# A change to a kernel

A Trainium2 kernel in Tile. Each change is traced through the code before it is run; then its result is given, and at the end why.

## The inputs

From the reference program:

~~~python
D_MODEL = 1024
BATCH = 1
SEQ = 2048
DEPTH = 1
N_MIXERS = 2
POOL_EXPAND = 2
D_POOL = POOL_EXPAND * D_MODEL
POOL_WINDOWS = (2, 4, 8, 16)
N_POOL_GROUPS = len(POOL_WINDOWS)
POOL_GROUP = D_POOL // N_POOL_GROUPS
HEAD_DIM = 64
N_HEADS = D_MODEL // HEAD_DIM
N_KV = 4
HPG = N_HEADS // N_KV
D_ATT = N_HEADS * HEAD_DIM
D_KV = N_KV * HEAD_DIM
N_BRANCH = 3
CMP_BLOCK = 32
CMP_STRIDE = 16
CMP_HIDDEN = 4 * HEAD_DIM
SEL_BLOCK = 64
SEL_TOPN = 8
WINDOW = 256
Q_BLOCK = 64
NSA_SPLITS = (D_ATT, D_KV, D_KV, D_KV, D_KV, D_KV, D_KV, D_ATT, N_BRANCH * N_HEADS)
NSA_VALUE_SLOTS = (2, 4, 6)
D_NSA_IN = sum(NSA_SPLITS)
N_POOL_LAYERS = (DEPTH + N_MIXERS - 1) // N_MIXERS
N_NSA_LAYERS = DEPTH // N_MIXERS
DN_ALPHA = (2.0 * DEPTH) ** 0.25
DN_BETA = (8.0 * DEPTH) ** -0.25
LN_EPS = 1e-5
NEG_INF = -1e30
FORCE_SCORE = 1e9
kernel_name = 'hybrid_pool_nsa_deepnorm'
_drawn_inputs = setup_inputs
def setup_inputs(seed: int = 0) -> dict:
    key = jax.random.key(seed)
    k = jax.random.split(key, 16)
    nA, nB = N_POOL_LAYERS, N_NSA_LAYERS
    def nrm(kk, shape, scale):
        return jax.random.normal(kk, shape, jnp.float32) * scale
    pool_col = jnp.asarray(np.concatenate([np.full(D_POOL, DN_BETA), np.ones(D_POOL)]), dtype=jnp.float32)
    nsa_col = jnp.asarray(np.concatenate([np.full(n, DN_BETA if s in NSA_VALUE_SLOTS else 1.0)
                                          for s, n in enumerate(NSA_SPLITS)]), dtype=jnp.float32)
    return {
        'x': nrm(k[0], (BATCH, SEQ, D_MODEL), 1.0),
        'ln_g': 1.0 + nrm(k[1], (DEPTH, D_MODEL), 0.02),
        'ln_b': nrm(k[2], (DEPTH, D_MODEL), 0.02),
        'pool_w_in': nrm(k[3], (nA, D_MODEL, 2 * D_POOL), D_MODEL ** -0.5) * pool_col,
        'pool_w_grp': nrm(k[4], (nA, N_POOL_GROUPS, POOL_GROUP, POOL_GROUP), POOL_GROUP ** -0.5),
        'pool_scale': 1.0 + nrm(k[5], (nA, D_POOL), 0.02),
        'pool_w_out': nrm(k[6], (nA, D_POOL, D_MODEL), D_POOL ** -0.5 * DN_BETA),
        'nsa_w_in': nrm(k[7], (nB, D_MODEL, D_NSA_IN), D_MODEL ** -0.5) * nsa_col,
        'nsa_cmp_pos_k': nrm(k[8], (nB, CMP_BLOCK, HEAD_DIM), 0.02),
        'nsa_cmp_w1_k': nrm(k[9], (nB, CMP_BLOCK * HEAD_DIM, CMP_HIDDEN), (CMP_BLOCK * HEAD_DIM) ** -0.5),
        'nsa_cmp_w2_k': nrm(k[10], (nB, CMP_HIDDEN, HEAD_DIM), CMP_HIDDEN ** -0.5),
        'nsa_cmp_pos_v': nrm(k[11], (nB, CMP_BLOCK, HEAD_DIM), 0.02),
        'nsa_cmp_w1_v': nrm(k[12], (nB, CMP_BLOCK * HEAD_DIM, CMP_HIDDEN), (CMP_BLOCK * HEAD_DIM) ** -0.5),
        'nsa_cmp_w2_v': nrm(k[13], (nB, CMP_HIDDEN, HEAD_DIM), CMP_HIDDEN ** -0.5),
        'nsa_w_out': nrm(k[14], (nB, D_ATT, D_MODEL), D_ATT ** -0.5 * DN_BETA),
    }
def setup_inputs(seed=0):
    import zlib
    import numpy as np
    out = dict(_drawn_inputs(seed))
    spreads = {}
    factors = {'ln_b': 2.781, 'pool_scale': 8.0}
    for name, (base, spread) in spreads.items():
        noise = np.random.default_rng([zlib.crc32(name.encode()), seed]).standard_normal(out[name].shape)
        drawn = base * np.exp(spread * noise) if base else spread * noise
        out[name] = __import__('jax').numpy.asarray(drawn.astype(out[name].dtype))
    for name, factor in factors.items():
        out[name] = (out[name] * factor).astype(out[name].dtype)
    return out
~~~

## The kernel

This version passes the check below.

~~~python
from contextlib import ExitStack
import concourse.bass as bass
import concourse.tile as tile
from concourse import mybir
from concourse._compat import with_exitstack
F32 = mybir.dt.float32
F32R = mybir.dt.float32r
AF = mybir.ActivationFunctionType
OP = mybir.AluOpType
P = 128
S = 2048
D = 1024
DP = 2048
NG = 4
GC = DP // NG
WINDOWS = (2, 4, 8, 16)
ALPHA = 2.0 ** 0.25
EPS = 1e-5
HS = S // 2
KD = D // P
KC = GC // P
NT = DP // P
NP = NT // 2
B = 512
Q = B // 2
OFF = 16
WARM = 19
ORDER = (4, 5, 6, 7, 2, 3, 0, 1)
RIGHT = ((0, "v"), (1, "v"), (4, "z"), (4, "v"), (5, "z"), (5, "v"), (6, "z"), (6, "v"))
W2 = 5
RAW = 6
SCRATCH = 1024
A_SLOT = (0, 1, 6, 2, 3, 4, 5)
class Cell:
    def __init__(self, buf=None):
        self.buf, self.w, self.r = buf, [], []
class Buf:
    def __init__(self, ring, index):
        self.ring, self.index, self.cells, self.users, self.tile = ring, index, {}, [], None
    def __getitem__(self, key):
        if key not in self.cells:
            self.cells[key] = Cell(self)
        return self.cells[key]
class Ring:
    def __init__(self, plan, n, make):
        self.plan, self.n, self.make, self.bufs, self.made = plan, n, make, [], 0
    def take(self, make=None):
        b = Buf(self, len(self.bufs))
        b.make = make or self.make
        b.gate = Op(None, 0, None)
        b.gate.before = [o.gate for o in self.bufs[-1:]]
        if b.index >= self.n:
            b.gate.before += self.bufs[b.index - self.n].users
        b.gate.n = len(self.plan.ops)
        self.plan.ops.append(b.gate)
        self.bufs.append(b)
        return b
class Op:
    def __init__(self, eng, cost, run, size=0):
        self.eng, self.cost, self.run, self.size = eng, cost, run, size
        self.deps, self.succ, self.bufs, self.start, self.before = set(), [], [], None, []
DVE_FIX, DVE_COL = 0.155, 1.04e-3
ACT_FIX, ACT_COL = 0.21, 0.84e-3
MM3 = 0.68
ISSUE = 0.42
RATE = 0.33
LANDING = 2.0
AHEAD = 3.0
SEEN = {"PE": 0.35, "ACT": 0.15, "DVE": 0.15, "POOL": 0.25}
WAIT = 0.15
class Plan:
    def __init__(self):
        self.ops = []
    def add(self, eng, cost, run, R=(), W=(), size=0):
        op = Op(eng, cost, run, size)
        deps = set()
        for c in R:
            deps.update(c.w)
        for c in W:
            deps.update(c.w)
            deps.update(c.r)
        for c in (*R, *W):
            b = c.buf
            if b is not None and b not in op.bufs:
                op.bufs.append(b)
                op.before.append(b.gate)
                if b.index >= b.ring.n:
                    deps.update(b.ring.bufs[b.index - b.ring.n].users)
        for c in R:
            c.r.append(op)
        for c in W:
            c.w, c.r = [op], []
        for b in op.bufs:
            b.users.append(op)
        deps.discard(op)
        op.deps = {d for d in deps if not (d.eng == "PE" and eng == "PE")}
        op.n = len(self.ops)
        self.ops.append(op)
        return op
    def record(self):
        t = 12.0
        for o in self.ops:
            for d in o.deps:
                d.succ.append(o)
            o.then = []
            if o.eng == "PE":
                o.due = t
                t += o.cost
        for o in self.ops:
            for d in o.before:
                d.then.append(o)
            o.then += o.succ
        for o in reversed(self.ops):
            late = min((s.due for s in o.then), default=t + 10 + 1e-3 * o.n)
            if o.eng is None:
                o.due = late
                continue
            gone = LANDING + o.size / RATE / 1e3 if o.size else SEEN[o.eng if isinstance(o.eng, str) else "DVE"]
            late -= o.cost + gone
            o.due = min(o.due, late) if o.eng == "PE" else late
        self.ops = [o for o in self.ops if o.eng is not None]
        engines = ("PE", "ACT", "DVE", "POOL", "SP")
        free = {e: 0.0 for e in engines}
        ready = {e: [] for e in engines}
        pe = [o for o in self.ops if o.eng == "PE"]
        at, bus, done = 0, 0.0, 0
        left = {o: len(o.deps) for o in self.ops}
        est = {o: 0.0 for o in self.ops}
        gone = set()
        for o in self.ops:
            if not o.deps and o.eng != "PE":
                for e in ((o.eng,) if isinstance(o.eng, str) else o.eng):
                    ready[e].append(o)
        def takes(o):
            for b in o.bufs:
                if b.tile is None:
                    for i in range(b.ring.made, b.index + 1):
                        if i >= b.ring.n and any(u.start is None for u in b.ring.bufs[i - b.ring.n].users):
                            return False
            return True
        while done < len(self.ops):
            best = None
            for e in engines:
                if e == "PE":
                    can = [pe[at]] if at < len(pe) and left[pe[at]] == 0 else []
                else:
                    can = ready[e]
                can = [o for o in can if takes(o)]
                if not can:
                    continue
                first = min(max(free[e], est[o], bus - AHEAD if o.size else 0.0) for o in can)
                o = min((o for o in can if est[o] <= first + WAIT), key=lambda o: (o.due, o.n))
                start = max(free[e], est[o])
                if o.size:
                    start = max(start, bus - AHEAD)
                if best is None or start < best[0]:
                    best = (start, e, o)
            assert best is not None, "nothing can run"
            start, e, o = best
            if e == "PE":
                at += 1
            else:
                for r in ((o.eng,) if isinstance(o.eng, str) else o.eng):
                    ready[r].remove(o)
            for b in o.bufs:
                while b.tile is None:
                    r = b.ring
                    r.bufs[r.made].tile = r.bufs[r.made].make()
                    r.made += 1
            if isinstance(o.eng, str):
                o.run()
            else:
                o.run(e)
            free[e] = end = start + o.cost
            o.start = start
            if o.size:
                bus = max(bus, end) + o.size / RATE / 1e3
                end = bus + LANDING
            else:
                end += SEEN[e]
            done += 1
            for s in o.succ:
                est[s] = max(est[s], end)
                left[s] -= 1
                if left[s] == 0 and s.eng != "PE":
                    for r in ((s.eng,) if isinstance(s.eng, str) else s.eng):
                        ready[r].append(s)
        return max(free.values())
@with_exitstack
def pool_mixer_kernel(ctx: ExitStack, tc, x, xT, wuT, wz, wg, scale, wo, ln_g, ln_b, out):
    nc = tc.nc
    plan = Plan()
    const = ctx.enter_context(tc.tile_pool(name="const", bufs=1))
    xp = ctx.enter_context(tc.tile_pool(name="xp", bufs=KD // 2))
    wp = ctx.enter_context(tc.tile_pool(name="wp", bufs=W2))
    rp = ctx.enter_context(tc.tile_pool(name="rp", bufs=RAW))
    zp = ctx.enter_context(tc.tile_pool(name="zp", bufs=2))
    vp = ctx.enter_context(tc.tile_pool(name="vp", bufs=1))
    np_ = ctx.enter_context(tc.tile_pool(name="np", bufs=2))
    sm = ctx.enter_context(tc.tile_pool(name="sm", bufs=4))
    ps = ctx.enter_context(tc.tile_pool(name="ps", bufs=8, space=bass.MemoryType.PSUM))
    dr = ctx.enter_context(tc.tile_pool(name="dr", bufs=1, space=bass.MemoryType.DRAM))
    halo = const.tile([P, NT, OFF], F32, name="halo")
    sc = const.tile([P, NT], F32, name="sc")
    inv = const.tile([P, OFF], F32, name="inv")
    mhalf = const.tile([P, 1], F32, name="mhalf")
    gain = const.tile([P, D], F32, name="gain")
    shift = const.tile([P, D], F32, name="shift")
    wv_d = [dr.tile([P, 2, KD, P], F32, name=f"wv{p}") for p in range(NP)]
    g_d = [[dr.tile([P, 7, B], F32, name=f"g{h}_{p}") for p in range(NP)] for h in range(2)]
    wt_d = [dr.tile([P, 4, B], F32, name=f"wt{k}") for k in range(NP)]
    banks = Ring(plan, 8, lambda: ps.tile([P, B], F32, name="acc"))
    raws = Ring(plan, RAW, lambda: rp.tile([P, 2, B], F32, name="raw"))
    w2s = Ring(plan, W2, lambda: wp.tile([P, 2, 2, B], F32R, name="w2"))
    zr = Ring(plan, 2, lambda: zp.tile([P, 2, HS], F32, name="z"))
    vr = Ring(plan, 1, lambda: vp.tile([P, 2, OFF + HS], F32, name="v"))
    nr = Ring(plan, 2, lambda: np_.tile([P, OFF + HS], F32, name="n"))
    xhs = Ring(plan, KD // 2, lambda: xp.tile([P, 7, B], F32R, name="xh"))
    xls = Ring(plan, KD // 2, lambda: xp.tile([P, 7, B], F32R, name="xl"))
    mvs = Ring(plan, 4, lambda: sm.tile([P, 2], F32, name="mv"))
    rstds = Ring(plan, 4, lambda: sm.tile([P, 1], F32, name="rstd"))
    statss = Ring(plan, 8, lambda: sm.tile([P, 2, 6], F32, name="stats", bufs=8))
    cells = {}
    def cell(*key):
        return cells.setdefault(key, Cell())
    def f32(ap):
        return ap.bitcast(F32)
    def dve(cols, run, R, W):
        return plan.add("DVE", DVE_FIX + DVE_COL * cols, run, R, W)
    def act(cols, run, R, W):
        return plan.add("ACT", ACT_FIX + ACT_COL * cols, run, R, W)
    def dma(kb, run, R, W):
        return plan.add("SP", ISSUE, run, R, W, size=kb)
    def split(cols, hi, lo, src, R, H, L):
        act(cols, lambda: nc.scalar.activation(hi(), src(), AF.Copy), R, H)
        dve(cols, lambda: nc.vector.tensor_sub(lo(), src(), f32(hi())), [*R, *H], L)
    def mm3(o, a, b, first, last, R, W):
        def run():
            (ah, al), (bh, bl), acc = a(), b(), o()
            nc.tensor.matmul(acc, ah, bh, start=first, stop=False, skip_group_check=True)
            nc.tensor.matmul(acc, ah, bl, start=False, stop=False, skip_group_check=True)
            nc.tensor.matmul(acc, al, bh, start=False, stop=last, skip_group_check=True)
        plan.add("PE", MM3, run, R, W)
    def sums(t, a11, a21, a12, a22, cols, C, T):
        dve(cols, lambda: nc.vector.scalar_tensor_tensor(t()[:, 0], a21(), -1.0, a22(), op0=OP.mult, op1=OP.subtract),
            [C[1], C[3]], [T[0]])
        dve(cols, lambda: nc.vector.scalar_tensor_tensor(t()[:, 1], t()[:, 0], -1.0, a11(),
                                                         op0=OP.mult, op1=OP.subtract), [T[0], C[0]], [T[1]])
        dve(cols, lambda: nc.vector.tensor_sub(t()[:, 2], a11(), a21()), [C[0], C[1]], [T[2]])
        dve(cols, lambda: nc.vector.tensor_sub(t()[:, 3], a12(), t()[:, 1]), [C[2], T[1]], [T[3]])
    accs, wgs = {}, {}
    def fold(g, c):
        if c == 0:
            accs[g] = [banks.take() for _ in range(KD)]
        acc = accs[g]
        if c % 2 == 0:
            rg, tg = raws.take(), w2s.take()
            wgs[g] = tg
            r0 = c * P
            fine = g == 0 and c == 0
            for i in range(2):
                dma(256, lambda i=i: nc.sync.dma_start(rg.tile[:, i], wg[g, r0 + i * P:r0 + (i + 1) * P, :]),
                    [], [rg[i]])
                if fine:
                    split(B, lambda i=i: tg.tile[:, 0, i], lambda i=i: tg.tile[:, 1, i], lambda i=i: rg.tile[:, i],
                          [rg[i]], [tg["h", i]], [tg["l", i]])
                if i == 0 and fine:
                    ru, tu = load_u(g, c)
            if not fine:
                split(2 * B, lambda: tg.tile[:, 0], lambda: tg.tile[:, 1], lambda: rg.tile, [rg[0], rg[1]],
                      [tg["h", 0], tg["h", 1]], [tg["l", 0], tg["l", 1]])
                ru, tu = load_u(g, c)
        else:
            ru, tu = load_u(g, c)
        tg, i = wgs[g], c % 2
        for m in range(KD):
            b = m // 4
            cols = slice((m % 4) * P, (m % 4 + 1) * P)
            mm3(lambda m=m: acc[m].tile,
                lambda b=b, cols=cols: (tu.tile[:, 0, b, cols], tu.tile[:, 1, b, cols]),
                lambda: (tg.tile[:, 0, i], tg.tile[:, 1, i]), c == 0, c == KC - 1,
                [tu["h", b], tu["l", b], tg["h", i], tg["l", i]], [acc[m]["d"]])
        if c < KC - 1:
            return
        for half in range(2):
            if g == NG - 1 and half == 1:
                e = vr.take(lambda: vp.tile([P, 2, 2, 4, P], F32, name="v"))
            else:
                e = zr.take(lambda: zp.tile([P, 2, 2, 4, P], F32, name="z"))
            for k in range(4):
                def ev(eng, k=k, e=e, half=half):
                    o = e.tile[:, :, :, k, :]
                    a = acc[half * 4 + k].tile.rearrange("p (q c i) -> p q c i", q=2, c=2)
                    if eng == "ACT":
                        nc.scalar.activation(o, a, AF.Copy)
                    else:
                        nc.vector.tensor_copy(o, a)
                plan.add(("ACT", "DVE"), 0.65, ev, [acc[half * 4 + k]["d"]], [e[k]])
            for q in range(2):
                p = 2 * g + q
                dma(512, lambda q=q, p=p, e=e, half=half: nc.sync.dma_start(wv_d[p][:, :, half * 4:half * 4 + 4, :],
                                                                            e.tile[:, q]),
                    [e[k] for k in range(4)], [cell("wv", p, half)])
    def load_u(g, c):
        ru, tu = raws.take(), w2s.take()
        r = g * GC + c * P
        fine = g == 0 and c == 0
        for b in range(2):
            dma(256, lambda b=b: nc.sync.dma_start(ru.tile[:, b], wuT[r:r + P, b * B:(b + 1) * B]), [], [ru[b]])
            if fine:
                split(B, lambda b=b: tu.tile[:, 0, b], lambda b=b: tu.tile[:, 1, b], lambda b=b: ru.tile[:, b],
                      [ru[b]], [tu["h", b]], [tu["l", b]])
        if not fine:
            split(2 * B, lambda: tu.tile[:, 0], lambda: tu.tile[:, 1], lambda: ru.tile, [ru[0], ru[1]],
                  [tu["h", 0], tu["h", 1]], [tu["l", 0], tu["l", 1]])
        return ru, tu
    xh, xl = {}, {}
    GROUP = (0, 1, 1, 3, 3, 3, 3)
    def x_job(h, k, half):
        ra, rs = nr.take(), nr.take()
        if half == 0:
            xh[h, k], xl[h, k] = xhs.take(), xls.take()
        H, L = xh[h, k], xl[h, k]
        cols = slice(half * Q, (half + 1) * Q)
        def blocks(b):
            return b.tile[:, :4 * Q].rearrange("p (a b) -> p a b", a=4)
        for a in range(2):
            kk = k + a * KD // 2
            src = xT[kk * P:(kk + 1) * P, h * HS:(h + 1) * HS].rearrange("p (a b) -> p a b", a=2)[:, :, cols]
            dma(256, lambda a=a, src=src: nc.sync.dma_start(blocks(ra)[:, 2 * a:2 * a + 2], src), [], [ra[a]])
        C = [ra[0], ra[0], ra[1], ra[1]]
        sums(lambda: blocks(rs), *[lambda i=i: blocks(ra)[:, i] for i in range(4)], Q, C, [rs[i] for i in range(4)])
        for to, frm, n, R in ((0, 0, 1, [ra[0]]), (1, 2, 2, [ra[1]]), (3, 0, 4, [rs[i] for i in range(4)])):
            src = rs if to == 3 else ra
            split(n * Q, lambda to=to, n=n: H.tile[:, to:to + n, cols], lambda to=to, n=n: L.tile[:, to:to + n, cols],
                  lambda src=src, frm=frm, n=n: blocks(src)[:, frm:frm + n], R, [H[to, half]], [L[to, half]])
    zs = {}
    def up(h, p, kind):
        e, o, t1, t2 = (raws.take() for _ in range(4))
        for c, b in enumerate((e, o)):
            if kind == "z":
                dma(512, lambda c=c, b=b: nc.sync.dma_start(b.tile.rearrange("p a b -> p (a b)"), wz[p, c]), [], [b["d"]])
            else:
                dma(512, lambda c=c, b=b: nc.sync.dma_start(b.tile.rearrange("p a b -> p (a b)"),
                                                            wv_d[p][:, c].rearrange("p k i -> p (k i)")),
                    [cell("wv", p, 0), cell("wv", p, 1)], [b["d"]])
        w = [w2s.take() for _ in range(4)]
        def sp(i, src, R, n=2):
            split(n * B, lambda: w[i].tile[:, 0, :n], lambda: w[i].tile[:, 1, :n], src, R, [w[i]["h"]], [w[i]["l"]])
        sp(0, lambda: e.tile, [e["d"]])
        dve(B, lambda: nc.vector.tensor_sub(t1.tile[:, 0], e.tile[:, 0], o.tile[:, 0]), [e["d"], o["d"]], [t1[0]])
        dve(B, lambda: nc.vector.tensor_add(t1.tile[:, 1], o.tile[:, 1], t1.tile[:, 0]), [o["d"], t1[0]], [t1[1]])
        sp(1, lambda: t1.tile, [t1[0], t1[1]])
        dve(B, lambda: nc.vector.tensor_sub(t2.tile[:, 0], o.tile[:, 1], o.tile[:, 0]), [o["d"]], [t2[0]])
        dve(B, lambda: nc.vector.tensor_sub(t2.tile[:, 1], e.tile[:, 1], t1.tile[:, 1]), [e["d"], t1[1]], [t2[1]])
        sp(2, lambda: t2.tile, [t2[0], t2[1]])
        sp(3, lambda: o.tile[:, 1:2], [o["d"]], 1)
        acc = {b: banks.take() for b in "YVX"}
        if kind == "z":
            zs[p] = me = zr.take()
            off = 0
        else:
            me = vr.take()
            off = OFF
            if h == 0:
                plan.add("POOL", 0.2, lambda: nc.gpsimd.memset(me.tile[:, :, :OFF], 0.0), [], [me["o"]])
            else:
                plan.add("POOL", 0.3, lambda: nc.gpsimd.tensor_copy(me.tile[:, :, :OFF], halo[:, 2 * p:2 * p + 2, :]),
                         [cell("halo", p)], [me["o"]])
        fin = AF.Silu if kind == "z" else AF.Copy
        def dest(c, half):
            return me.tile[:, c, off + half * B:off + (half + 1) * B]
        def product(j, b, i, n, start):
            slot = A_SLOT[j - 1]
            for k in range(4):
                cols = slice(k * P, (k + 1) * P)
                H, L = xh[h, k], xl[h, k]
                mm3(lambda: acc[b].tile, lambda cols=cols: (w[i].tile[:, 0, n, cols], w[i].tile[:, 1, n, cols]),
                    lambda H=H, L=L: (H.tile[:, slot], L.tile[:, slot]), start and k == 0, k == 3,
                    [w[i]["h"], w[i]["l"], *[X[GROUP[slot], q] for X in (H, L) for q in range(2)]], [acc[b]["d"]])
        def copy(c, half, b, func=AF.Copy):
            act(B, lambda: nc.scalar.activation(dest(c, half), acc[b].tile, func), [acc[b]["d"]], [me[c, half]])
        def add(c, half, b):
            dve(B, lambda: nc.vector.tensor_add(dest(c, half), dest(c, half), acc[b].tile),
                [acc[b]["d"], me[c, half]], [me[c, half]])
        product(1, "Y", 0, 0, True)
        act(B, lambda: nc.scalar.activation(acc["X"].tile, acc["Y"].tile, AF.Copy), [acc["Y"]["d"]], [acc["X"]["d"]])
        product(5, "V", 1, 0, True)
        copy(1, 1, "V")
        product(6, "X", 1, 1, False)
        copy(1, 0, "X")
        product(2, "Y", 0, 1, False)
        copy(0, 0, "Y", fin)
        product(7, "X", 2, 0, False)
        add(1, 1, "X")
        product(3, "V", 3, 0, False)
        add(1, 0, "V")
        product(4, "X", 2, 1, False)
        copy(0, 1, "X", fin)
        if kind == "z":
            act(2 * B, lambda: nc.scalar.activation(me.tile[:, 1], me.tile[:, 1], fin), [me[1, 0], me[1, 1]],
                [me[1, 0], me[1, 1]])
            return
        win = WINDOWS[p // 2]
        z = zs[p]
        if h == 0:
            plan.add("POOL", 0.3, lambda: nc.gpsimd.tensor_copy(halo[:, 2 * p:2 * p + 2, :], me.tile[:, :, HS:]),
                     [me[0, 1], me[1, 1]], [cell("halo", p)])
        for c in range(2):
            V = [me["o"], me[c, 0], me[c, 1]]
            t = 2 * p + c
            cur = None
            if win == 2:
                cur = n = nr.take()
                dve(HS, lambda n=n, c=c: nc.vector.tensor_sub(n.tile[:, OFF:], me.tile[:, c, OFF - 1:OFF + HS - 1],
                                                              me.tile[:, c, OFF:]), V, [n["d"]])
                if h == 0:
                    dve(1, lambda n=n: nc.vector.memset(n.tile[:, OFF:OFF + 1], 0.0), [n["d"]], [n["d"]])
            else:
                d = 1
                while d < win:
                    n = nr.take()
                    def shifted(n=n, s=cur, d=d, c=c):
                        a = me.tile[:, c] if s is None else s.tile
                        lo = OFF - (win - 2 * d)
                        nc.vector.tensor_add(n.tile[:, lo:], a[:, lo:], a[:, lo - d:OFF + HS - d])
                    dve(HS, shifted, V if cur is None else [cur["d"]], [n["d"]])
                    cur = n
                    d *= 2
                if h == 0:
                    dve(OFF, lambda n=n: nc.vector.scalar_tensor_tensor(
                        n.tile[:, OFF:OFF + win - 1], n.tile[:, OFF:OFF + win - 1], float(win), inv[:, :win - 1],
                        op0=OP.mult, op1=OP.mult), [n["d"], cell("inv")], [n["d"]])
                dve(HS, lambda n=n, c=c: nc.vector.scalar_tensor_tensor(
                    n.tile[:, OFF:], n.tile[:, OFF:], 1.0 / win, me.tile[:, c, OFF:], op0=OP.mult, op1=OP.subtract),
                    [n["d"], *V], [n["d"]])
            dve(HS * 1.04, lambda n=n, c=c, t=t: nc.vector.scalar_tensor_tensor(
                z.tile[:, c], n.tile[:, OFF:], sc[:, t:t + 1], z.tile[:, c], op0=OP.mult, op1=OP.mult),
                [n["d"], cell("sc"), z[c, 0], z[c, 1]], [z[c, 0], z[c, 1]])
        def t():
            return me.tile.rearrange("p a b -> p (a b)")[:, :4 * B].rearrange("p (a b) -> p a b", a=4)
        T = [me["t", i] for i in range(4)]
        for c in T:
            c.r = [u for k in ("o", (0, 0), (0, 1), (1, 0), (1, 1)) for u in (*me[k].r, *me[k].w)]
        sums(t, lambda: z.tile[:, 0, :B], lambda: z.tile[:, 0, B:], lambda: z.tile[:, 1, :B], lambda: z.tile[:, 1, B:],
             B, [z[0, 0], z[0, 1], z[1, 0], z[1, 1]], T)
        dma(256, lambda: nc.sync.dma_start(g_d[h][p][:, 0], z.tile[:, 0, :B]), [z[0, 0]], [cell("g", h, p, 0)])
        dma(512, lambda: nc.sync.dma_start(g_d[h][p][:, 1:3], z.tile[:, 1].rearrange("p (a b) -> p a b", a=2)),
            [z[1, 0], z[1, 1]], [cell("g", h, p, 1), cell("g", h, p, 2)])
        for i in (0, 2):
            dma(512, lambda i=i: nc.sync.dma_start(g_d[h][p][:, 3 + i:5 + i], t()[:, i:i + 2]), [T[i], T[i + 1]],
                [cell("g", h, p, 3 + i), cell("g", h, p, 4 + i)])
    def right_sums(k):
        u, v = raws.take(), raws.take()
        for a, b in enumerate((u, v)):
            r = (2 * k + a) * P
            dma(512, lambda r=r, b=b: nc.sync.dma_start(b.tile, wo[r:r + P, :].rearrange("p (a b) -> p a b", a=2)),
                [], [b[0], b[1]])
        b11, b12, b21, b22 = (lambda: u.tile[:, 0]), (lambda: u.tile[:, 1]), (lambda: v.tile[:, 0]), (lambda: v.tile[:, 1])
        dve(B, lambda: nc.vector.tensor_sub(b11(), b11(), b12()), [u[0], u[1]], [u[0]])
        dve(B, lambda: nc.vector.tensor_sub(b12(), b22(), b12()), [u[1], v[1]], [u[1]])
        dve(B, lambda: nc.vector.tensor_add(b22(), b22(), b11()), [v[1], u[0]], [v[1]])
        dve(B, lambda: nc.vector.tensor_sub(b21(), b21(), b22()), [v[0], v[1]], [v[0]])
        dma(512, lambda: nc.sync.dma_start(wt_d[k][:, 0:2], u.tile), [u[0], u[1]], [cell("wt", k, 0), cell("wt", k, 1)])
        dma(512, lambda: nc.sync.dma_start(wt_d[k][:, 2:4], v.tile), [v[0], v[1]], [cell("wt", k, 2), cell("wt", k, 3)])
    def down(h):
        Z = [banks.take() for _ in range(4)]
        Y = [banks.take() for _ in range(4)]
        places = [zr.take(), zr.take(), vr.take()]
        stats = {(half, m): statss.take() for half in range(2) for m in range(4)}
        def row(half, m):
            if half == 0:
                b = places[m // 2]
                return b, lambda: b.tile[:, m % 2]
            if m < 2:
                b = places[2]
                return b, lambda: b.tile[:, m, :D]
            b = places[1 + m]
            return b, lambda: b.tile[:, :D]
        def load_rows(rows):
            for half, m in rows:
                if half == 1 and m >= 2:
                    places.append(nr.take())
                b, r = row(half, m)
                r0 = h * HS + half * B + m * P
                dma(512, lambda r=r, r0=r0: nc.sync.dma_start(r(), x[r0:r0 + P, :]), [], [b[half, m, 0], b[half, m, 1]])
        def load(j, k, raw):
            even, odd = (wo[(2 * k + a) * P:(2 * k + a + 1) * P, :] for a in range(2))
            one, two = slice(0, B), slice(B, D)
            t = wt_d[k]
            right, R = {1: (even[:, one], []), 2: (odd[:, one], []), 3: (odd[:, two], []),
                        4: (t[:, 2], [cell("wt", k, 2)]), 5: (t[:, 0], [cell("wt", k, 0)]),
                        6: (t[:, 3], [cell("wt", k, 3)]), 7: (t[:, 1], [cell("wt", k, 1)])}[j]
            slot = A_SLOT[j - 1]
            dma(256, lambda: nc.sync.dma_start(raw.tile[:, 0], g_d[h][k][:, slot]), [cell("g", h, k, slot)], [raw[0]])
            dma(256, lambda: nc.sync.dma_start(raw.tile[:, 1], right), R, [raw[1]])
        def step_of(j, k):
            raw, w = raws.take(), w2s.take()
            load(j, k, raw)
            split(2 * B, lambda: w.tile[:, 0], lambda: w.tile[:, 1], lambda: raw.tile, [raw[0], raw[1]], [w["h"]], [w["l"]])
            return (lambda: (w.tile[:, 0, 0], w.tile[:, 1, 0])), (lambda: (w.tile[:, 0, 1], w.tile[:, 1, 1])), [w["h"], w["l"]]
        def spare_step(j, k, b):
            raw = raws.take()
            load(j, k, raw)
            split(2 * B, lambda: b.tile[:, 0:2], lambda: b.tile[:, 2:4], lambda: raw.tile, [raw[0], raw[1]],
                  [b["h"]], [b["l"]])
            return (lambda: (b.tile[:, 0], b.tile[:, 2])), (lambda: (b.tile[:, 1], b.tile[:, 3])), [b["h"], b["l"]]
        def rest_step(j, k, bs):
            raw = raws.take()
            load(j, k, raw)
            for i, b in enumerate(bs):
                split(B, lambda b=b: b.tile[:, 4], lambda b=b: b.tile[:, 5], lambda i=i: raw.tile[:, i], [raw[i]],
                      [b["h2"]], [b["l2"]])
            return ((lambda: (bs[0].tile[:, 4], bs[0].tile[:, 5])), (lambda: (bs[1].tile[:, 4], bs[1].tile[:, 5])),
                    [b[c] for b in bs for c in ("h2", "l2")])
        def mm(bank, ops, m, first, last):
            left, right, R = ops
            cols = slice(m * P, (m + 1) * P)
            mm3(lambda: bank[m].tile, lambda: tuple(a[:, cols] for a in left()), right, first, last, R, [bank[m]["d"]])
        def read(j, m):
            half, n = {1: (0, 0), 2: (0, 0), 6: (0, 1), 5: (1, 1), 7: (1, 1), 3: (0, 1), 4: (1, 0)}[j]
            bank = (Z if j in (2, 5, 3) else Y)[m]
            b, r = row(half, m)
            c = b[half, m, n]
            cols = slice(n * B, (n + 1) * B)
            if j in (1, 6, 5, 4):
                dve(B, lambda: nc.vector.scalar_tensor_tensor(r()[:, cols], r()[:, cols], ALPHA, bank.tile,
                                                              op0=OP.mult, op1=OP.add), [bank["d"], c], [c])
            else:
                dve(B, lambda: nc.vector.tensor_add(r()[:, cols], r()[:, cols], bank.tile), [bank["d"], c], [c])
            if j in (2, 7, 3, 4):
                st = stats[half, m]
                dve(B, lambda: nc.vector.bn_stats(st.tile[:, n, :], r()[:, cols]), [c], [st[n]])
        def norm(half, m):
            b, r = row(half, m)
            st, mv, rstd = stats[half, m], mvs.take(), rstds.take()
            c = [b[half, m, 0], b[half, m, 1]]
            dve(64, lambda: nc.vector.bn_aggr(mv.tile, st.tile.rearrange("p a b -> p (a b)")), [st[0], st[1]], [mv["d"]])
            dve(1, lambda: nc.vector.tensor_scalar_add(rstd.tile, mv.tile[:, 1:2], EPS), [mv["d"]], [rstd["d"]])
            plan.add("POOL", 1.4, lambda: nc.gpsimd.tensor_tensor(rstd.tile, rstd.tile, mhalf, op=OP.pow),
                     [rstd["d"], cell("mhalf")], [rstd["d"]])
            dve(1.04 * D, lambda: nc.vector.scalar_tensor_tensor(r(), r(), mv.tile[:, 0:1], gain, op0=OP.subtract,
                                                                 op1=OP.mult), [mv["d"], cell("gain"), st[0], st[1], *c], c)
            dve(1.04 * D, lambda: nc.vector.scalar_tensor_tensor(r(), r(), rstd.tile, shift, op0=OP.mult, op1=OP.add),
                [rstd["d"], cell("shift"), *c], c)
            r0 = h * HS + half * B + m * P
            dma(512, lambda: nc.sync.dma_start(out[r0:r0 + P, :], r()), c, [])
        def add_x(m):
            b, r = row(1, m)
            dve(B, lambda: nc.vector.scalar_tensor_tensor(Y[m].tile, r()[:, :B], ALPHA, Y[m].tile, op0=OP.mult,
                                                          op1=OP.add), [Y[m]["d"], b[1, m, 0]], [Y[m]["d"]])
        def last_norm(m, pieces):
            b, r = row(1, m)
            st, mv, rstd = stats[1, m], mvs.take(), rstds.take()
            dve(B, lambda: nc.vector.bn_stats(st.tile[:, 0, :], Y[m].tile), [Y[m]["d"]], [st[0]])
            dve(64, lambda: nc.vector.bn_aggr(mv.tile, st.tile.rearrange("p a b -> p (a b)")), [st[0], st[1]], [mv["d"]])
            dve(1, lambda: nc.vector.tensor_scalar_add(rstd.tile, mv.tile[:, 1:2], EPS), [mv["d"]], [rstd["d"]])
            plan.add("POOL", 1.4, lambda: nc.gpsimd.tensor_tensor(rstd.tile, rstd.tile, mhalf, op=OP.pow),
                     [rstd["d"], cell("mhalf")], [rstd["d"]])
            for n in range(2):
                cols = slice(n * B, (n + 1) * B)
                dve(B, lambda n=n, cols=cols: nc.vector.scalar_tensor_tensor(
                    r()[:, cols], Y[m].tile if n == 0 else r()[:, cols], mv.tile[:, 0:1], gain[:, cols],
                    op0=OP.subtract, op1=OP.mult),
                    [mv["d"], cell("gain"), st[0], st[1], Y[m]["d"], b[1, m, n]], [b[1, m, n]])
            r0 = h * HS + B + m * P
            for lo, hi in pieces:
                cols = slice(lo, hi)
                c = b[1, m, "out", lo]
                c.w = [*b[1, m, 0].w, *b[1, m, 1].w]
                dve(hi - lo, lambda cols=cols: nc.vector.scalar_tensor_tensor(
                    r()[:, cols], r()[:, cols], rstd.tile, shift[:, cols], op0=OP.mult, op1=OP.add),
                    [rstd["d"], cell("shift"), c], [c])
                dma((hi - lo) // 2, lambda cols=cols: nc.sync.dma_start(out[r0:r0 + P, cols], r()[:, cols]), [c], [])
        load_rows([(0, m) for m in range(4)] + [(1, 0), (1, 1)])
        n = 0
        for j in (1, 2, 6, 5, 7) if h == 1 else (1, 2, 6, 5, 7, 3, 4):
            bank = Z if j in (2, 5, 3) else Y
            if j == 5:
                load_rows([(1, 2), (1, 3)])
            for i, k in enumerate(ORDER):
                ops = step_of(j, k)
                for m in range(4):
                    mm(bank, ops, m, i == 0 and j in (1, 2, 5), i == NP - 1)
                n += 1
                if h == 0 and n % 3 == 0 and n // 3 <= 8:
                    x_job(1, (n // 3 - 1) // 2, (n // 3 - 1) % 2)
            for m in range(4):
                read(j, m)
                if j == 3:
                    norm(0, m)
                if j == 4:
                    norm(1, m)
        if h == 0:
            return
        spare = [(xhs if i % 2 == 0 else xls).take() for i in range(8)]
        ops = {}
        for i, k in enumerate(ORDER):
            ops[3, k] = spare_step(3, k, spare[i])
        for i, k in enumerate(ORDER):
            ops[4, k] = rest_step(4, k, spare[2 * i:2 * i + 2]) if i < 4 else step_of(4, k)
        for m in range(4):
            add_x(m)
        for m in range(4):
            for j, bank in ((3, Z), (4, Y)):
                for i, k in enumerate(ORDER):
                    mm(bank, ops[j, k], m, False, i == NP - 1)
                if j == 3:
                    read(j, m)
                    norm(0, m)
                else:
                    last_norm(m, ((0, D),) if m < 3 else ((0, 384), (384, 768), (768, D)))
    def constants():
        nc.vector.memset(mhalf, -0.5)
    plan.add("POOL", 0.3, lambda: nc.gpsimd.iota(inv, pattern=[[1, OFF]], base=1, channel_multiplier=0,
                                                 allow_small_or_imprecise_dtypes=True), [], [cell("inv")])
    dve(OFF, lambda: nc.vector.reciprocal(inv, inv), [cell("inv")], [cell("inv")])
    dve(1, constants, [], [cell("mhalf")])
    for g in range(NG):
        for c in range(KC):
            fold(g, c)
            i = g * KC + c
            if i % 2 == 0:
                x_job(0, i // 4, i // 2 % 2)
    dma(8, lambda: nc.sync.dma_start(sc, scale), [], [cell("sc")])
    dve(4, lambda: nc.vector.tensor_scalar_mul(sc[:, :GC // P], sc[:, :GC // P], 0.5), [cell("sc")], [cell("sc")])
    dma(512, lambda: nc.sync.dma_start(gain, ln_g.to_broadcast([P, D])), [], [cell("gain")])
    dma(512, lambda: nc.sync.dma_start(shift, ln_b.to_broadcast([P, D])), [], [cell("shift")])
    for h in range(2):
        for i, p in enumerate(ORDER):
            for kind in "zv":
                up(h, p, kind)
                if h == 0 and (i, kind) in RIGHT:
                    right_sums(ORDER[RIGHT.index((i, kind))])
        down(h)
    warm = const.tile([P, 2 * P], mybir.dt.bfloat16, name="warm")
    tiny = const.tile([P, 1], F32, name="tiny")
    nc.vector.memset(warm, 0.0)
    nc.vector.memset(tiny, 0.0)
    nc.scalar.activation(tiny, tiny, AF.Silu)
    acc = ps.tile([P, B], F32, name="acc")
    for i in range(WARM):
        nc.tensor.matmul(acc[:, :2 * P], warm[:, :P], warm, start=True, stop=True)
    plan.record()
_OUT = (1, S, D)
def kernel(**inputs):
    import numpy as np
    import concourse.bacc as bacc
    from concourse.bass_utils import run_bass_kernel_spmd
    x = np.asarray(inputs["x"])[0]
    w_in = np.asarray(inputs["pool_w_in"])[0]
    wz = w_in[:, DP:].reshape(KD, P, NP, 2, P).transpose(2, 3, 1, 0, 4).reshape(NP, 2, P, KD * P)
    host = {
        "x": x,
        "xT": x.T,
        "wuT": w_in[:, :DP].T,
        "wz": wz,
        "wg": np.asarray(inputs["pool_w_grp"])[0],
        "scale": np.asarray(inputs["pool_scale"])[0].reshape(NT, P).T,
        "wo": np.asarray(inputs["pool_w_out"])[0],
        "ln_g": np.asarray(inputs["ln_g"])[0:1],
        "ln_b": np.asarray(inputs["ln_b"])[0:1],
    }
    nc = bacc.Bacc("TRN2", target_bir_lowering=False, num_devices=1, dynamic_dma_scratch_size=SCRATCH)
    arrays, args = {}, {}
    for name, a in host.items():
        a = np.ascontiguousarray(a)
        arrays[f"in_{name}"] = a
        args[name] = nc.dram_tensor(f"in_{name}", a.shape, mybir.dt.from_np(a.dtype), kind="ExternalInput").ap()
    out = nc.dram_tensor("out_y", _OUT, F32, kind="ExternalOutput").ap()
    with tile.TileContext(nc) as tc:
        pool_mixer_kernel(tc, **args, out=out.rearrange("b s d -> (b s) d"))
    r = run_bass_kernel_spmd(nc, [arrays], core_ids=[0])
    return r.results[0]["out_y"]
~~~

## The check

Each version is built for the chip and then run in the instruction-level simulator with its race detector on. The run must end, and the outputs must be finite and agree with the reference within bounds. A version can fail by a data race, a semaphore race, a deadlock, NaN or inf, wrong values, a read of memory that it has not written, or a refusal by the build. The simulator fills memory that was never written with NaN and refuses most reads of bytes that still belong to an earlier tile. Tile gives a tile its slot at its first write; tiles of one tag take their slots in the order in which the code first writes them, while other ready work may be reordered; a deadlock over slots is found when the kernel is built. The race detector takes semaphore waits and drains, with what follows from them, as order. Queue order serves between TensorE's matmuls and transposes, except in the row-tile case below; on another engine it does not order a compute instruction's write after an earlier compute instruction's read, whatever the distance. It also counts as data races, when nothing orders them, two engines on one PSUM bank and 32-partition quadrant, reads included; two matmuls from different row tiles of one tiling mode into one bank and quadrant; and two Pool instructions in which different Q7 cores both read or both write the same 16 partitions, the cores being counted from each operand's start partition. A wait on an engine's compute instruction covers its earlier compute instructions. Most reads of SBUF or PSUM bytes last written under another tensor's name are refused, padding included.

## Change 1, to the kernel above

~~~diff
--- before.py
+++ after.py
@@ -241,6 +241,18 @@
             nc.tensor.matmul(acc, ah, bl, start=False, stop=False, skip_group_check=True)
             nc.tensor.matmul(acc, al, bh, start=False, stop=last, skip_group_check=True)
         plan.add("PE", MM3, run, R, W)
+    def mm3_pair(oa, ob, aa, ab, b, swap, first, last, R, W):
+        def run():
+            (bh, bl) = b()
+            both = [(oa(), aa()), (ob(), ab())]
+            for i, (x, y) in enumerate(((0, 0), (0, 1), (1, 0))):
+                for half in range(2):
+                    o, w = both[half ^ swap]
+                    rows = slice(half * P // 2, (half + 1) * P // 2)
+                    nc.tensor.matmul(o, w[x][rows], (bh, bl)[y][rows], start=first and i == 0, stop=last and i == 2,
+                                     skip_group_check=True, tile_position=(half * P // 2, 0))
+        plan.add("PE", MM3, run, R, W)
+    PAIRS = ((0, 2, 0), (1, 3, 0), (0, 2, 1), (1, 3, 1))
     def sums(t, a11, a21, a12, a22, cols, C, T):
         dve(cols, lambda: nc.vector.scalar_tensor_tensor(t()[:, 0], a21(), -1.0, a22(), op0=OP.mult, op1=OP.subtract),
             [C[1], C[3]], [T[0]])
@@ -273,13 +285,13 @@
         else:
             ru, tu = load_u(g, c)
         tg, i = wgs[g], c % 2
-        for m in range(KD):
-            b = m // 4
-            cols = slice((m % 4) * P, (m % 4 + 1) * P)
-            mm3(lambda m=m: acc[m].tile,
-                lambda b=b, cols=cols: (tu.tile[:, 0, b, cols], tu.tile[:, 1, b, cols]),
-                lambda: (tg.tile[:, 0, i], tg.tile[:, 1, i]), c == 0, c == KC - 1,
-                [tu["h", b], tu["l", b], tg["h", i], tg["l", i]], [acc[m]["d"]])
+        for b in range(2):
+            for m, n, swap in PAIRS:
+                left = [lambda b=b, cols=slice(a * P, (a + 1) * P): (tu.tile[:, 0, b, cols], tu.tile[:, 1, b, cols])
+                        for a in (m, n)]
+                mm3_pair(lambda b=b, m=m: acc[4 * b + m].tile, lambda b=b, n=n: acc[4 * b + n].tile, *left,
+                         lambda: (tg.tile[:, 0, i], tg.tile[:, 1, i]), swap, c == 0 and not swap, c == KC - 1 and swap == 1,
+                         [tu["h", b], tu["l", b], tg["h", i], tg["l", i]], [acc[4 * b + m]["d"], acc[4 * b + n]["d"]])
         if c < KC - 1:
             return
         for half in range(2):
@@ -517,6 +529,12 @@
             left, right, R = ops
             cols = slice(m * P, (m + 1) * P)
             mm3(lambda: bank[m].tile, lambda: tuple(a[:, cols] for a in left()), right, first, last, R, [bank[m]["d"]])
+        def mm_rows(bank, ops, first, last):
+            left, right, R = ops
+            for m, n, swap in PAIRS:
+                a, b = (lambda cols=slice(i * P, (i + 1) * P): tuple(t[:, cols] for t in left()) for i in (m, n))
+                mm3_pair(lambda m=m: bank[m].tile, lambda n=n: bank[n].tile, a, b, right, swap, first and not swap,
+                         last and swap == 1, R, [bank[m]["d"], bank[n]["d"]])
         def read(j, m):
             half, n = {1: (0, 0), 2: (0, 0), 6: (0, 1), 5: (1, 1), 7: (1, 1), 3: (0, 1), 4: (1, 0)}[j]
             bank = (Z if j in (2, 5, 3) else Y)[m]
@@ -580,8 +598,7 @@
                 load_rows([(1, 2), (1, 3)])
             for i, k in enumerate(ORDER):
                 ops = step_of(j, k)
-                for m in range(4):
-                    mm(bank, ops, m, i == 0 and j in (1, 2, 5), i == NP - 1)
+                mm_rows(bank, ops, i == 0 and j in (1, 2, 5), i == NP - 1)
                 n += 1
                 if h == 0 and n % 3 == 0 and n // 3 <= 8:
                     x_job(1, (n // 3 - 1) // 2, (n // 3 - 1) % 2)
~~~

### Trace

1. The hunks, in order.
- Hunk 1 adds `mm3_pair` and `PAIRS`. One call issues six matmuls, K = 64 each, alternating `tile_position=(0, 0)` and `(64, 0)`, into two PSUM banks.
- Hunk 2, in `fold`: the eight `mm3` calls per `c` become 2 × 4 `mm3_pair` calls on `acc[4*b+m]`, `acc[4*b+n]`, reading `tu` and `tg` (tag "w2").
- Hunk 3 adds `mm_rows` in `down`, four `mm3_pair` calls on `bank[m]`, `bank[n]`.
- Hunk 4 replaces the four `mm` calls of the main `j` loop of `down` with `mm_rows`. The last loop for `h == 1` keeps `mm`.
- No pool, tile shape, DMA or non-PE instruction changes.

2. Operands. `w[x][rows]` is `tu.tile[:, 0 or 1, b, cols]` cut to partitions 0:64 or 64:128, shape [64, 128], float32r, SBUF. `(bh, bl)[y][rows]` is [64, 512] on the same partitions. The output `o` is a whole `acc` tile, [128, 512] fp32, one bank from partition 0. The Trainium skill, "TensorE: Matmul & The Clock Gate", states that the tile position must match the operands' start partitions, row from SBUF and column from PSUM. For `half = 1`, `rows = slice(64, 128)` and the position is `(64, 0)`; for `half = 0`, `(0, 0)`. Both agree with that rule. Whether float32r is accepted with a 64-row tile, the Trainium skill does not say; this stays a small open risk of refusal.

3. Late binding. `run()` executes in `plan.record()`. In `fold`, `left` binds `b` and `cols` as defaults, the output lambdas bind `b, m` and `b, n`, and `swap`, `first`, `last` are arguments. The default `slice(a * P, ...)` is evaluated inside the comprehension. `tg, i = wgs[g], c % 2` is fixed per `fold` call and `b` as loop variable is not captured free. In `mm_rows`, `a, b = (lambda cols=slice(i * P, ...) ...)` binds per `i`, and `left`, `bank` are fixed per call. Every lambda sees the intended values.

4. Arithmetic, `fold` with g = 0, c = 0, b = 0. `both[half ^ swap]` selects the bank together with its own left operand.
- Call (0, 2, 0): half 0 → bank 0 rows 0:64; half 1 → bank 2 rows 64:128.
- Call (1, 3, 0): bank 1 rows 0:64; bank 3 rows 64:128.
- Call (0, 2, 1): half 0 → `both[1]`, bank 2 rows 0:64; half 1 → bank 0 rows 64:128.
- Call (1, 3, 1): bank 3 rows 0:64; bank 1 rows 64:128.
Each bank receives both row halves, each with hi·hi, hi·lo, lo·hi. The sum equals that of `mm3`, in another order of addition.

5. Accumulation flags. `start=first and i == 0` with `first = c == 0 and not swap`: at c = 0 each of banks 0, 2, 1, 3 gets exactly one start, on its first matmul, which writes all 128 partitions and 512 columns. For c = 1, 2, 3 none starts. `stop` falls on `i == 2` of the swap call at c = 3, the last write of each bank. In `down`, `first` is `i == 0 and j in (1, 2, 5)` and not swap, so Y starts at j = 1, Z at j = 2 and again at j = 5, once per bank. Each group owns its bank, so no start clears another group's bits. Values hold if the writes are ordered.

6. Cross-engine cells. `R` is unchanged; `W` now names both banks. In `fold(g, 0)` for g ≥ 1, call (0, 2, 0) needs the evacuation of the earlier holders of ring indices 0 and 2. Those evacuations depend on PE ops of `fold(g-1, 3)`, all earlier in the PE list. In `down`, `read(j, m)` follows all `mm_rows` of that `j`, and the next write of the bank lists its cell in `W`, which collects `c.r`. No cycle arises in the plan.

7. Slot order. The first writes of tag "acc" now come as 0, 2, 1, 3, 4, 6, 5, 7 of each eight. `while b.tile is None` makes tiles in ring order, and `takes` requires all users of indices up to `b.index - 8` to have started. For g = 1, tile 10 is first written before tile 9. Each needs any free slot of 8; slots are freed by the eight evacuations of g = 0, which need `zr` tiles, none of which waits on a g = 1 matmul. In `down`, Y is first written at j = 1 and Z at j = 2. At most eight tiles are live, so no slot deadlock follows.

8. Row tiles in one bank. Is anything ordering the row-tile-0 writes of a bank against its row-tile-64 writes? The PE stream for g = 0, c = 0, b = 0, as bank@row:
- matmuls 1–6: 0@0, 2@64, 0@0, 2@64, 0@0, 2@64
- 7–12: 1@0, 3@64, three times
- 13–18: 2@0, 0@64, three times
- 19–24: 3@0, 1@64, three times
Neighbours always differ in bank. But bank 2 is written from row tile 64 at matmul 6 and from row tile 0 at matmul 13; bank 0 from row tile 0 at 5 and row tile 64 at 14. All cover four quadrants, in the same 64-row tiling mode. The Trainium skill, "PSUM — Partial Sum Buffer", states that different row tiles cannot access one bank at the same time and that software must synchronise them; two such writes raise a collision.

9. What orders 6 against 13? Six matmuls of distance, which is queue order only, and the check excludes queue order across row tiles. The plan emits no semaphore, and `op.deps = {d for d in deps if not (d.eng == "PE" and eng == "PE")}` drops PE-to-PE edges anyway. Tile gives two TensorE instructions on one bank queue order alone, and here both row tiles share one `acc` tile.

10. An indirect order? It would need another engine to wait on matmul 6 or later, and matmul 13 to wait on that engine. Matmul 13 reads `tu.tile[:, 0, 0, 256:384]` and `tg.tile[:, 0, 0]`, written by the ACT copies in `split`, which depend on the DMAs into `ru`, `rg` and on no matmul: these are the first "w2" tiles. The lo halves come from the DVE subtractions, likewise before any matmul result is touched. Banks 0–3 are first read after c = 3. No wait on the PE exists that early, so the pair is unordered on every schedule.

11. The remaining places. The pattern repeats for b = 1 (banks 4–7), for every `c`, and between trips: bank 0 ends c = 0 at row tile 64 and begins c = 1 at row tile 0. `mm_rows` has the same four-call sequence on Y or Z for each `k`. The unchanged `mm`, `product` and warm-up matmuls use full 128 rows.

12. Weighing. Operands, flags, sums and slots close in steps 2–7. A refusal of float32r with a row tile would come first but rests on nothing printed. The unordered writes from row tiles 64 and 0 into bank `acc[2]`, and 0 and 64 into `acc[0]`, are certain and arrive within the first fourteen matmuls of `fold(0, 0)`. The forecast is a data race on a PSUM bank.

Verdict before the run: it fails with a data race (chance of passing: 10 in 100).

### Result

The version failed with a data race.

~~~text
PsumBankConflict: PSUM bank conflict (core 0): PE WRITE(acc_177) and the earlier PE WRITE(acc_177) both use PSUM bank 6, partitions 0-31, and nothing orders them: the earlier instruction is PE instruction #44 and engine PE is only synchronized with PE instructions through #0. PSUM collision: two Tensor Engine matmuls from different row tiles (stationary operands at SBUF partitions 64 and 0, tiling mode 64x128) write the same PSUM bank quadrant (partitions 0-127 and 0-127) without ordering. The PE array runs different row tiles of one tiling mode concurrently; on trn2 this is NRT error 1004 (PSUM_COLLISION) at 4 or more fp32 columns per matmul and silently wrong sums at 1-2 columns.
Prior Instruction I-183 :  PE Matmult out=[dt.float32@acc_177_set:[[512, 128], [1, 512]]] in=[dt.float32r@w2_162_set+131072:[[2048, 64], [1, 512]], dt.float32r@w2_166_set+132352:[[2048, 64], [1, 128]]] start_tensor_calc=False stop_tensor_calc=False tile_size=(64, 128) tile_position=(64, 0) 
Current Instruction I-196 :  PE Matmult out=[dt.float32@acc_177_set:[[512, 128], [1, 512]]] in=[dt.float32r@w2_162_set:[[2048, 64], [1, 512]], dt.float32r@w2_166_set+256:[[2048, 64], [1, 128]]] start_tensor_calc=False stop_tensor_calc=False tile_size=(64, 128) tile_position=(0, 0) 
~~~

## Trying a fix

Steps 8 to 10 found this. I-183 is matmul 6: `acc[2]`, rows 64:128, lo weights at offset 1024 + 256. I-196 is matmul 13, same bank `acc_177`, rows 0:64. The `swap` call lacks a semaphore path; eight live accumulators leave no separate bank per row tile.

~~~diff
--- before.py
+++ after.py
@@ -243,4 +243,7 @@
         plan.add("PE", MM3, run, R, W)
     def mm3_pair(oa, ob, aa, ab, b, swap, first, last, R, W):
+        if not first:
+            for o, c in zip((oa, ob), W):
+                dve(1, lambda o=o: nc.vector.tensor_copy(o()[:, :1], o()[:, :1]), [c], [c])
         def run():
             (bh, bl) = b()
@@ -250,5 +253,5 @@
                     o, w = both[half ^ swap]
                     rows = slice(half * P // 2, (half + 1) * P // 2)
-                    nc.tensor.matmul(o, w[x][rows], (bh, bl)[y][rows], start=first and i == 0, stop=last and i == 2,
+                    nc.tensor.matmul(o, w[x][rows], (bh, bl)[y][rows], start=first and i == 0, stop=i == 2,
                                      skip_group_check=True, tile_position=(half * P // 2, 0))
         plan.add("PE", MM3, run, R, W)
~~~

Each switch of row tile in a bank now has a one-column vector copy of that bank in between: it waits for the old row tile, and the next matmul waits for it. Calls with `first` meet a new bank or one already read. The copy keeps the value, and `stop` closes each call as `product` does before its reads. The 968 added copies alter the planned order; a hidden order fault is the main remaining risk. Chance of passing: 83 in 100.

The patched version passed the check.

The pass confirms that a vector copy between two row tiles of one bank supplies the missing order, and that accumulation continues after it; no chip ran it. The fault is cured: the matmuls wait. The pair inside a call stays free to overlap; overlap across a handover in a bank is given up. At j = 6, 7, 3 and 4 the first copies repeat order that `read` gives. The `stop` hunk was not tested alone.

## Why change 1 failed

The rule comes from the message: two matmuls from different row tiles of one tiling mode may not write one bank and quadrant at once, and software must order them. The old `mm3` used all 128 rows, so queue order sufficed. On a chip an overlap raises error 1004; whether six matmuls of distance overlap there: not run.

The trace in hindsight. Steps 8 to 10 decided it and hold: step 8 listed exactly the pair reported, and steps 9 and 10 found no wait on the PE between the two. The failing build had already accepted float32r with a 64-row tile, which settles the doubt of step 2, and found no slot deadlock (step 7). The handover between trips in step 11 remains in the patched version, with a copy at each. The sums of steps 4 and 5 were run to the end only there, with `stop` moved to the end of every call.

To carry over. When a matmul is split into row tiles with `tile_position`, list the matmuls that write each PSUM bank and quadrant in order and check that every change of row tile of one tiling mode there is ordered by a semaphore wait or a drain from the earlier matmul to the later one, for instance through another engine's access to that bank; alternating banks or leaving a few matmuls between is queue order only.
